# A change to a kernel

A Trainium2 kernel in raw Bass. Each change is traced through the code before it is run; then its result is given, and at the end why.

## The inputs

From the reference program:

~~~python
D_MODEL = 2048
BATCH = 1
SEQ = 256
DEPTH = 1
HEAD_DIM = 128
D_MIX = D_MODEL
RET_WIDTH = D_MIX // 2
FOX_WIDTH = D_MIX - RET_WIDTH
RET_HEADS = RET_WIDTH // HEAD_DIM
FOX_HEADS = FOX_WIDTH // HEAD_DIM
RET_CHUNK = 128
FOX_BLOCK = 128
ROPE_BASE = 10000.0
N_GROUPS = 4
EXPERTS_PER_GROUP = 8
N_EXPERTS = N_GROUPS * EXPERTS_PER_GROUP
TOP_K_FINE = 2
D_EXPERT = D_MODEL // 4
N_MOD = 6
EPS = 1e-6
IN_COLS = 4 * RET_WIDTH + 3 * FOX_WIDTH + FOX_HEADS
kernel_name = "hybrid_retention_fox_hmoe_layer"
_drawn_inputs = setup_inputs
def setup_inputs(seed: int = 0) -> dict:
    key = jax.random.key(seed)
    ks = jax.random.split(key, 24)
    f32 = jnp.float32
    dm = D_MODEL
    nrm = lambda k, shape, sc: jax.random.normal(k, shape, f32) * sc
    gain = lambda k, shape: 1.0 + 0.02 * jax.random.normal(k, shape, f32)
    w_in_main = nrm(ks[2], (DEPTH, dm, IN_COLS - FOX_HEADS), dm ** -0.5)
    w_in_forget = nrm(ks[3], (DEPTH, dm, FOX_HEADS), 0.1 * dm ** -0.5)
    return {
        "x": jax.random.normal(ks[0], (BATCH, SEQ, dm), f32),
        "c": jax.random.normal(ks[1], (BATCH, dm), f32),
        "ada_w": nrm(ks[4], (DEPTH, dm, N_MOD * dm), 0.5 * dm ** -0.5),
        "ada_b": nrm(ks[5], (DEPTH, N_MOD * dm), 0.01),
        "norm_pre_mix": gain(ks[6], (DEPTH, dm)),
        "norm_post_mix": gain(ks[7], (DEPTH, dm)),
        "w_in": jnp.concatenate([w_in_main, w_in_forget], axis=-1),
        "fox_f_bias": 2.0 + 4.0 * jax.random.uniform(ks[8], (DEPTH, FOX_HEADS), f32),
        "ret_gn_w": gain(ks[9], (DEPTH, RET_WIDTH)),
        "fox_qn_w": gain(ks[10], (DEPTH, HEAD_DIM)),
        "fox_kn_w": gain(ks[11], (DEPTH, HEAD_DIM)),
        "fox_on_w": gain(ks[12], (DEPTH, FOX_WIDTH)),
        "w_out": nrm(ks[13], (DEPTH, D_MIX, dm), D_MIX ** -0.5),
        "norm_pre_ffn": gain(ks[14], (DEPTH, dm)),
        "norm_post_ffn": gain(ks[15], (DEPTH, dm)),
        "router_coarse_w": nrm(ks[16], (DEPTH, dm, N_GROUPS), dm ** -0.5),
        "router_coarse_b": nrm(ks[17], (DEPTH, N_GROUPS), 0.01),
        "router_fine_w": nrm(ks[18], (DEPTH, dm, N_EXPERTS), dm ** -0.5),
        "router_fine_b": nrm(ks[19], (DEPTH, N_EXPERTS), 0.01),
        "w1": nrm(ks[20], (DEPTH, N_EXPERTS, dm, D_EXPERT), dm ** -0.5),
        "w3": nrm(ks[21], (DEPTH, N_EXPERTS, dm, D_EXPERT), dm ** -0.5),
        "w2": nrm(ks[22], (DEPTH, N_EXPERTS, D_EXPERT, dm), D_EXPERT ** -0.5),
    }
def setup_inputs(seed=0):
    import zlib
    import numpy as np
    out = dict(_drawn_inputs(seed))
    spreads = {}
    factors = {'norm_post_ffn': 8.0, 'router_fine_b': 2.976}
    for name, (base, spread) in spreads.items():
        noise = np.random.default_rng([zlib.crc32(name.encode()), seed]).standard_normal(out[name].shape)
        drawn = base * np.exp(spread * noise) if base else spread * noise
        out[name] = __import__('jax').numpy.asarray(drawn.astype(out[name].dtype))
    for name, factor in factors.items():
        out[name] = (out[name] * factor).astype(out[name].dtype)
    return out
~~~

## The kernel

This version passes the check below. Parts that the changes do not touch are left out, as marked.

~~~python
from contextlib import ExitStack, contextmanager
import numpy as np
import concourse.bass as bass
from concourse import mybir
F32 = mybir.dt.float32
F32R = mybir.dt.float32r
I32 = mybir.dt.int32
U32 = mybir.dt.uint32
ALU = mybir.AluOpType
ACT = mybir.ActivationFunctionType
AX_X = mybir.AxisListType.X
P = 128
S, D = 256, 2048
TT = S // P
KC = D // P
DH = 128
H = 8
HW = H * DH
CH = 512
# ... lines 20 to 22 left out
NG, EG = 4, 8
# ... lines 24 to 30 stand in the diff
EPS = 1e-6
# ... lines 32 to 44 left out
T_ONE = T_QADD + 1
# ... lines 46 to 72 left out
class Steps:
    def __init__(self, eng, sem):
        self.eng, self.sem, self.n, self.past = eng, sem, 0, 0
    def link(self, ins):
        ins.then_inc(self.sem, 1)
        self.n += 1
        self.eng.wait_ge(self.sem, self.past + self.n)
    @contextmanager
    def loop(self, i, per, count, first=0):
        n0 = self.n
        outer = self.past
        self.past = self.past + (i - first) * per if first else self.past + i * per
        yield
        assert self.n - n0 == per, (self.n - n0, per)
        self.n = n0 + per * count
        self.past = outer
def build(nc, a, table, decay_table, out):
    ctx = ExitStack()
    def sem(name):
        return ctx.enter_context(nc.semaphore(name))
# ... lines 93 to 103 left out
    bank = ctx.enter_context(nc.psum_tensor("bank", [P, 8, CH], F32))
    def at(kb, cols):
        o = int(kb * KB)
        return arena[:, o:o + cols]
    WH, WL = (rounded[n][:, :].rearrange("p (s j n) -> p s j n", s=4, j=2) for n in ("wh", "wl"))
# ... lines 109 to 114 stand in the diff
    HACC = at(112, 2 * D).rearrange("p (v n) -> p v n", v=2)
# ... lines 116 to 127 stand in the diff
    VRET, GATE, VFOX = (RAW[:, :, i * HW:(i + 1) * HW] for i in (2, 3, 6))
    ST = RAW[:, 0, 4 * HW:4 * HW + 768].rearrange("p (b n) -> p b n", b=2)
    PR = RAW[:, 0, 4 * HW + 768:5 * HW + 256].rearrange("p (b n) -> p b n", b=2)
    PRT = RAW[:, 0, 5 * HW + 256:5 * HW + 768].rearrange("p (b n) -> p b n", b=2)
    FQB = RAW[0:2 * H, 0, 5 * HW + 768:6 * HW]
    ONW = RAW[:, 1, 4 * HW:5 * HW]
    BST = RAW[:, 1, 5 * HW:5 * HW + 16 * 6].rearrange("p (u n) -> p u n", n=6)
    BAG = RAW[:, 1, 5 * HW + 128:5 * HW + 160].rearrange("p (u n) -> p u n", n=2)
# ... lines 136 to 150 stand in the diff
    YG = at(176, TT * D).rearrange("p (t d) -> p t d", t=TT)
    H2T = at(48, KC * S).rearrange("p (j s) -> p j s", j=KC)
    YACC = at(64, TT * D).rearrange("p (t d) -> p t d", t=TT)
# ... lines 154 to 168 left out
    TAB = small(TABLE)
    IDENT = TAB[:, T_ID:T_ID + P]
    ONES = TAB[:, T_ONE:T_ONE + P]
    TRI = TAB[:, T_TRI:T_TRI + P]
    IOTA = TAB[:, T_IOTA:T_IOTA + SLOTS]
    CV, CE, CA, NPRE, SH1, A1 = (small(KC) for _ in range(6))
# ... lines 175 to 190 left out
    CW = work(TT * NE).rearrange("p (t n) -> p t n", t=TT)
# ... lines 192 to 197 stand in the diff
    win_v = a["w_in"][0].rearrange("(p j) n -> p j n", j=KC)
# ... lines 199 to 209 left out
    dec_in, onw_in, hbias_in, abias_in = sem("decay_in"), sem("onw_in"), sem("hbias_in"), sem("abias_in")
    nw_in = sem("normw_in")
    hring_in = [sem(f"head_rows_in{u}") for u in range(4)]
    aring_in = [sem(f"ada_rows_in{u}") for u in range(2)]
    wr_in = [sem(f"w_unit_in{u}") for u in range(2)]
    crow_in = [sem(f"late_rows_in{u}") for u in range(2)]
    cbias_in = sem("late_bias_in")
    nw2_in = sem("norm_post_ffn_in")
# ... lines 218 to 223 left out
    arow_used, abias_used, acc_done = sem("ada_rows_used"), sem("ada_bias_used"), sem("ada_sum_done")
    mod_psum, mod_copied = sem("mod_ready"), sem("mod_copied")
# ... lines 226 to 236 stand in the diff
    qk_sq, qk_rt, rope_done, qk_norm = sem("qk_squares"), sem("qk_root"), sem("rope_done"), sem("qk_normed")
# ... lines 238 to 259 left out
    add_psum, added = sem("addend_ready"), sem("added")
# ... lines 261 to 269 stand in the diff
    @block.sync
    def _(sp):
        sp.dma_start(CV, a["c"].rearrange("b (p j) -> (b p) j", j=KC)).then_inc(c_in, 16)
        sp.dma_start(TAB, table).then_inc(tab_in, 16)
        for v in range(2):
            for u in range(4 if v == 0 else 0):
                sp.dma_start(HRING[:, u, :], ada_v[:, u, 0:D]).then_inc(hring_in[u], 16)
            with sp.Fori(1 - v, 4) as i:
                for u in range(4):
                    sp.wait_ge(hrow_used, 4 * i + (16 * v - 3) + u)
                    sp.dma_start(HRING[:, u, :], ada_v[:, bass.ds(4 * i + u, 1), v * D:(v + 1) * D]).then_inc(hring_in[u], 16)
        def win(chunk, u, first=False):
            if not first:
                sp.wait_ge(lo_done, 8 * chunk + (2 * u - 2))
# ... lines 284 to 301 stand in the diff
            ada(0, k, first=True)
        win(0, 2)
        win(0, 3)
# ... lines 305 to 336 stand in the diff
                for w in halves:
                    src = (w1_v, w3_v)[w]
                    sp.dma_start(w13[:, w], src[:, bass.ds(e, 1), 4 * u:4 * u + 4, :].rearrange("p e j n -> p (e j) n")).then_inc(er_in[u], 16)
            else:
                sp.dma_start(ER[:, u].rearrange("p (q n) -> p q n", q=2),
                             w2_v[:, bass.ds(e, 1), 2 * u - 8:2 * u - 6, :].rearrange("p e q n -> p (e q) n")).then_inc(er_in[u], 16)
        for n in range(2, 16):
            if n == 4:
                sp.wait_ge(mt_psum, 8)
            if 4 <= n < 12:
# ... lines 347 to 360 stand in the diff
            for u in range(6):
                sp.wait_ge(er_used, 6 * v + (u - 5))
                expert(e, u)
        with sp.Fori(1, NE) as e:
            expert_loop(e, e)
        sp.wait_ge(count_done, 1)
# ... lines 367 to 378 left out
    def _(act):
        st = Steps(act, s_step)
# ... lines 381 to 391 left out
        for r in range(2):
            act.dma_start(WF[:, :, r * H:(r + 1) * H], win_v[:, :, NT * HW:NT * HW + H]).then_inc(fgate_in, 16)
        act.dma_start(GNW, across(a["ret_gn_w"])).then_inc(gnw_in, 16)
# ... lines 395 to 401 stand in the diff
        for tt in range(TT):
# ... lines 403 to 405 left out
        act.activation(RS[:, 0:2], SS[:, 0:2], ACT.Sqrt, scale=1.0 / D, bias=EPSC).then_inc(xrt_done, 1)
        for g in range(8):
            act.wait_ge(xt_psum, g + 1)
            act.activation(HT[:, 2 * g:2 * g + 2, :], bank[:, g % 4, :], ACT.Copy).then_inc(xt_copied, 1)
        def high(n, gq):
            if not (isinstance(n, int) and n < 4):
                act.wait_ge(part_used, n - 3)
            if gq % 2 == 0:
                act.wait_ge(wr_in[gq // 2 % 2], (2 * n - 2 * gq) * 2 + (16 * (gq // 4) + 16))
            src = WR[:, gq // 2 % 2, 2 * (gq % 2):2 * (gq % 2) + 2, :]
            act.activation(WH[:, gq % 4], src, ACT.Copy).then_inc(hi_done, 1)
        for gq in range(4):
# ... lines 418 to 430 left out
        def iteration(it, last_gates=False):
            for b in range(2):
                for gq in range(8):
                    high(16 * it + (8 * b + gq), gq)
                    if last_gates and b == 1 and gq == 5:
                        act.wait_ge(fg_done, 1)
                        act.wait_ge(rope_done, 2)
                        act.wait_ge(ch_copied, 8)
# ... lines 439 to 457 stand in the diff
        iteration(5)
        iteration(6)
        act.wait_ge(qk_sq, 1)
# ... lines 461 to 468 stand in the diff
            t4, hp = g // 4, g % 4
            dst = QKT[:, t4, 2 * hp:2 * hp + 2, :]
            if t4 < 2:
# ... lines 472 to 479 stand in the diff
            kind, h, t = units[k]
            if kind == "ret":
                act.wait_ge(o_psum, k + 1)
                act.activation(MIX[:, :, h * DH:(h + 1) * DH], bank[:, 6 + k % 2, 0:2 * P], ACT.Copy).then_inc(o_copied, 1)
# ... lines 484 to 490 left out
        for k in range(NU + 2):
            if k < NU and units[k][0] == "fox":
                n = before("fox", k)
                act.wait_ge(lmax_done, n + 1)
# ... lines 495 to 500 stand in the diff
# ... lines 501 to 503 left out
            if 1 <= k <= NU and units[k - 1][0] == "fox":
# ... lines 505 to 509 left out
                act.activation(PRT[:, (k - 1) % 2, 0:w], bank[:, 2 + (k - 1) % 2, 0:w], ACT.Copy).then_inc(pt_copied, 1)
# ... lines 511 to 513 left out
# ... lines 514 to 520 stand in the diff
            act.wait_ge(mt_psum, g + 1)
            act.activation(MH[:, 2 * g:2 * g + 2, :], bank[:, mt_bank[g], :], ACT.Copy).then_inc(mt_copied, 1)
# ... lines 523 to 532 left out
        for n in range(4, 32):
            high(112 + n, n % 8)
# ... lines 535 to 541 stand in the diff
# ... lines 542 to 545 left out
        act.activation(RS[:, 0:2], RS[:, 2:4], ACT.Sqrt, scale=1.0 / D, bias=EPSC).then_inc(y_rt, 1)
# ... lines 547 to 569 left out
        def scalar_expert(g, b, v):
# ... lines 571 to 582 left out
            act.activation(YS[SLOTS * b:SLOTS * b + SLOTS, 0:2 * CH], bank[0:SLOTS, 4:6, :], ACT.Copy).then_inc(ye_act, 1)
# ... lines 584 to 586 left out
        def scalar_end():
            act.activation(JUNK[:, 7:8], EPSC, ACT.Sqrt)
            for tt in range(TT):
                act.wait_ge(sum_done, tt + 1)
# ... lines 591 to 598 stand in the diff
        with act.Fori(0, NP) as g:
# ... lines 600 to 607 left out
    def _(pe):
        def mm(o, l, r, start=True, stop=True):
            return pe.matmul(o, l, r, start=start, stop=stop, skip_group_check=True)
# ... lines 611 to 649 left out
        def project(it, b, first=False):
            if not first:
# ... lines 652 to 690 stand in the diff
# ... lines 691 to 696 left out
            for hh in range(2):
                for tt in range(TT):
# ... lines 699 to 710 stand in the diff
            if k >= 2:
                pe.wait_ge(st_done if units[k - 2][0] == "ret" else lmax_done, before(units[k - 2][0], k - 1))
            if kind == "ret":
                mm(sb[:, 0:S], QKT[:, 1, h, 0:P], QKT[:, 0, h, :])
                mm(sb[:, S:S + P], QKT[:, 1, h, P:S], QKT[:, 0, h, P:S]).then_inc(sc_psum, 1)
# ... lines 716 to 750 left out
        for k in range(NU + 2):
            if k < NU:
                scores(k)
            if 1 <= k <= NU:
# ... lines 755 to 762 stand in the diff
# ... lines 763 to 773 left out
        pe.wait_ge(late_row, 2)
        for cc in range(4):
            for gq in range(8):
# ... lines 777 to 799 stand in the diff
# ... lines 800 to 807 left out
        for tt in range(TT):
            pe.wait_ge(h2t_copied, 2 * tt + 2)
            pe.wait_ge(h2t_dve, 2 * tt + 2)
# ... lines 811 to 821 stand in the diff
        mm(bank[:, 4, NE:2 * NE], ONES, MK[:, 0, :], start=False)
        mm(bank[:, 4, 2 * NE:3 * NE], ONES, MK[:, 0, :], stop=False)
        mm(bank[:, 4, 2 * NE:3 * NE], ONES, MK[:, 1, :], start=False).then_inc(rank_psum, 1)
# ... lines 825 to 848 left out
        def expert(g, b):
            v = 2 * g + b
            for u in range(4):
                w13 = ER[:, u].rearrange("p (w j n) -> p w j n", w=2, j=4)
                if b == 0:
                    pe.wait_ge(xg_copied, 4 * g + (u + 1))
                pe.wait_ge(er_in[u], 32 * v + 32)
                for j in range(4):
                    for w in range(2):
                        k = 4 * u + j
                        last = mm(bank[SLOTS * w:SLOTS * w + SLOTS, 2, :], XT[:, k, SLOTS * b:SLOTS * b + SLOTS], w13[:, w, j, :],
                                  start=(k == 0), stop=(k == KC - 1))
                last.then_inc(er_used, 1)
            if b == 0:
                add_back(g)
            else:
                gather(g + 1, False)
                weights_turned(g)
                pe.wait_ge(ct_copied, g + 2)
            pe.wait_ge(hid_done, v + 1)
            pe.sem_inc(hid_seen, 1)
            for q in range(FQ):
                last = pe.transpose(bank[:, 3, q * SLOTS:(q + 1) * SLOTS],
                                    HID[SLOTS:P, :].rearrange("p (s q) -> p q s", q=FQ)[:, q, :], IDENT[SLOTS:P, SLOTS:P])
            last.then_inc(hidt_psum, 1)
            pe.wait_ge(hidt_copied, v + 1)
            pe.wait_ge(ye_act, v + 1)
            pe.wait_ge(ye_dve, v + 1)
            for q in range(FQ):
                u = 4 + q // 2
                w2t = ER[:, u].rearrange("p (q n) -> p q n", q=2)
                if q % 2 == 0:
                    pe.wait_ge(er_in[u], 16 * v + 16)
                for cc in range(2):
                    for w in range(2):
                        o = w * 2 * CH + cc * CH
                        last = mm(bank[SLOTS * w:SLOTS * w + SLOTS, 4 + cc, :], HIDT[:, q, :], w2t[:, q % 2, o:o + CH],
# ... lines 886 to 898 stand in the diff
# ... lines 899 to 908 left out
    def _(pool):
        def low(n, gq):
            pool.wait_ge(hi_done, n + 1)
            src = WR[:, gq // 2 % 2, 2 * (gq % 2):2 * (gq % 2) + 2, :]
            pool.tensor_tensor(WL[:, gq % 4], src, WH[:, gq % 4].bitcast(F32), ALU.subtract).then_inc(lo_done, 1)
# ... lines 914 to 916 left out
        def key_bias(h):
            if h >= 2:
                pool.wait_ge(sc_psum, H + 2 * h - 2)
            pool.tensor_scalar(FKB[0:16, h % 2, :], FG[0:16, :], TAB[0:16, T_SELA + h:T_SELA + h + 1],
                               TAB[0:16, T_SELB + h:T_SELB + h + 1], ALU.mult, ALU.add).then_inc(fkb_done, 1)
# ... lines 922 to 925 left out
# ... lines 926 to 937 stand in the diff
        for h in range(4, H):
            key_bias(h)
# ... lines 940 to 945 stand in the diff
            for gq in range(8):
                low(8 * c + gq, gq)
    @block.vector
    def _(dve):
        st = Steps(dve, v_step)
        tt_, ts_, stt = dve.tensor_tensor, dve.tensor_scalar, dve.scalar_tensor_tensor
        st.link(dve.memset(HACC, 0.0))
        dve.memset(ABIAS, 0.0).then_inc(zeroed, 1)
# ... lines 954 to 972 left out
        dve.sem_inc(hacc_done, 1)
# ... lines 974 to 978 left out
        for j in range(KC):
            ts_(HT[:, j, :], HT[:, j, :], A1[:, j:j + 1], SH1[:, j:j + 1], ALU.mult, ALU.add).then_inc(ht_done, 1)
        for j in range(KC):
            dve.wait_ge(hh_done, j + 1)
# ... lines 983 to 1011 stand in the diff
        st.link(ts_(z, bank[0:16, 6, 0:S], FBIAS[0:16, :], None, ALU.add))
        st.link(ts_(mn, z, -1.0, None, ALU.mult))
        tt_(az, z, mn, ALU.max).then_inc(fg_abs, 1)
# ... lines 1015 to 1020 stand in the diff
        dve.wait_ge(fg_done, 1)
        with dve.Fori(0, 2) as it, st.loop(it, ROWS + 12, 2):
            rows(it + 1)
            dve.wait_ge(ch_copied, 2 * it + 2)
            for tt in range(TT):
# ... lines 1026 to 1031 left out
                st.link(tt_(lo, lo, cos, ALU.mult))
                st.link(tt_(hi, hi, cos, ALU.mult))
                st.link(tt_(lo, lo, t2, ALU.subtract))
# ... lines 1035 to 1041 stand in the diff
        st.link(ts_(SCR, SCR, 1.0, None, ALU.add))
        st.link(dve.reciprocal(SCR, SCR))
# ... lines 1044 to 1050 stand in the diff
                x = tensor_of(it, tt)
                sq = SCR[:, tt, :].rearrange("p (h d) -> p h d", h=H)
# ... lines 1053 to 1059 stand in the diff
            for tt in range(TT):
                x = RAW[:, tt, (4 + i) * HW:(5 + i) * HW].rearrange("p (h d) -> p h d", h=H)
                r = RS[:, i * 16 + tt * H:i * 16 + tt * H + H].unsqueeze(2).to_broadcast([P, H, DH])
# ... lines 1063 to 1069 stand in the diff
            dst = QKT[:, t4, 2 * hp:2 * hp + 2, :].rearrange("p h s -> p (h s)")
            if t4 < 2:
# ... lines 1072 to 1077 stand in the diff
            kind, h, t = units[k]
            sb = bank[:, 4 + k % 2, :]
            dve.wait_ge(sc_psum, k + 1)
            if kind == "ret":
# ... lines 1082 to 1084 left out
                tt_(ST[:, k % 2, S:S + P], sb[:, S:S + P], DEC[:, h, 0:P], ALU.mult).then_inc(st_done, 1)
# ... lines 1086 to 1136 left out
        for g in range(8):
# ... lines 1138 to 1147 stand in the diff
        for cc in range(4):
            for tt in range(TT):
                yb = bank[:, 2 * cc + tt, :]
                dve.wait_ge(y_sq, 2 * cc + tt + 1)
                st.link(tt_(yb, yb, G1B[:, cc * CH:(cc + 1) * CH], ALU.mult))
# ... lines 1153 to 1159 stand in the diff
        def x1(tt):
            yg = bank[:, :, :].rearrange("p (c t) n -> p t c n", t=TT)[:, tt]
            xv = X[:, tt, :].rearrange("p (c n) -> p c n", c=4)
            stt(xv, yg, RS[:, tt:tt + 1], xv, ALU.mult, ALU.add).then_inc(x1_done, 1)
# ... lines 1164 to 1166 left out
        def h2(tt):
            dve.wait_ge(x1_rt, tt + 1)
            st.link(dve.reciprocal(RS[:, 6 + tt:7 + tt], RS[:, 6 + tt:7 + tt]))
            stt(H2[:, tt], H2[:, tt], RS[:, 6 + tt:7 + tt], by_j(SH2B), ALU.mult, ALU.add).then_inc(h2_done, 1)
# ... lines 1171 to 1238 left out
        def add_back(g, last=False):
            for n in range(8):
# ... lines 1241 to 1243 left out
                tt_(y, bank[:, 6 + n % 2, :], y, ALU.add).then_inc(added, 1)
                if last and n % 4 == 3:
                    dve.wait_ge(added, 8 * g + (n + 3))
                    dve.sem_inc(sum_done, 1)
        def vector_expert(g, b, v):
            dve.wait_ge(silu_done, v + 1)
            tt_(HID[SLOTS:P, :], SG[SLOTS:P, :], bank[SLOTS:P, 2, :], ALU.mult).then_inc(hid_done, 1)
# ... lines 1251 to 1253 left out
                add_back(g)
# ... lines 1255 to 1265 stand in the diff
        st.link(dve.tensor_reduce(JUNK[:, 4:5], bank[:, 4, 2 * NE:3 * NE], AX_X, ALU.max))
        dve.tensor_copy(icount[:, 0:1], JUNK[:, 4:5]).then_inc(count_done, 1)
# ... lines 1268 to 1273 stand in the diff
        most = dve.value_load(icount[0:1, 0:1], min_val=0, max_val=S)
        with dve.If(most > SLOTS):
            with dve.Fori(NP, ROUNDS * NP) as g:
                for b in range(2):
                    vector_expert(g, b, 2 * g + b)
# ... lines 1279 to 1285 stand in the diff
            dve.wait_ge(y2_rt, tt + 1)
            st.link(dve.reciprocal(RS[:, 10 + tt:11 + tt], RS[:, 10 + tt:11 + tt]))
            for half in range(2):
                c = slice(half * HW, (half + 1) * HW)
                stt(X[:, tt, c], YG[:, tt, c], RS[:, 10 + tt:11 + tt], X[:, tt, c], ALU.mult, ALU.add).then_inc(res_done, 1)
# ... lines 1291 to 1307 left out
~~~

## The check

Each version is built for the chip and then run in the instruction-level simulator with its race detector on. The run must end, and the outputs must be finite and agree with the reference within bounds. A version can fail by a data race, a semaphore race, a deadlock, NaN or inf, wrong values, a read of memory that it has not written, or a refusal by the build. The simulator fills memory that was never written with NaN and refuses most reads of bytes that still belong to an earlier tile.

## Change 1, to the kernel above

~~~diff
--- before.py
+++ after.py
@@ -24,7 +24,8 @@
 NE = NG * EG
 SLOTS = 64
 WARM_H2 = 3
-G2_EARLY = 12
+PW = 768
+PASSES = 7
 ROUNDS = S // SLOTS
 NP = NE // 2
 NV = ROUNDS * NE
@@ -109,6 +110,7 @@
     HH, HL, MH, ML = (rounded[n][:, :].rearrange("p (j s) -> p j s", j=KC) for n in ("hh", "hl", "mh", "ml"))
     X = at(0, TT * D).rearrange("p (t d) -> p t d", t=TT)
     MOD = at(16, 4 * D)
+    MOD_EARLY = PASSES * PW
     G1B, SH2B, SC2B, G2B = (MOD[:, i * D:(i + 1) * D] for i in range(4))
     WR = plain["w_units"][:, :].rearrange("p (u j n) -> p u j n", u=2, j=4)
     HRING = at(80, 4 * D).rearrange("p (u n) -> p u n", u=4)
@@ -116,12 +118,12 @@
     XS = at(176, TT * D).rearrange("p (t d) -> p t d", t=TT)
     HT = plain["h_columns"][:, :].rearrange("p (j s) -> p j s", j=KC)
     RAW = at(80, TT * NT * HW).rearrange("p (t n) -> p t n", t=TT)
-    ARING = at(32, 2 * 4 * CH).rearrange("p (u j n) -> p u j n", u=2, j=4)
-    ABIAS = at(171, CH)
+    ARING = at(36, 2 * 2 * PW).rearrange("p (u j n) -> p u j n", u=2, j=2)
+    ABIAS = at(172, PW)
     SCR = at(192, 2 * HW).rearrange("p (t n) -> p t n", t=TT)
-    GNW = at(28, HW)
-    AACC = at(169, CH)
-    WF = at(174, KC * 16).rearrange("p (j n) -> p j n", j=KC)
+    GNW = at(32, HW)
+    AACC = at(169, PW)
+    WF = at(136, KC * 16).rearrange("p (j n) -> p j n", j=KC)
     FG = at(175, S)
     QKT = at(137, 4 * H * S).rearrange("p (a h s) -> p a h s", a=4, h=H)
     MIX = RAW[:, :, 0:2 * HW]
@@ -136,15 +138,14 @@
     CST = RAW[:, 1, 5 * HW + 256:5 * HW + 512].rearrange("p (a u) -> p a u", a=16)
     CSQ = RAW[:, 1, 5 * HW + 512:5 * HW + 640]
     FKB = at(169, 2 * S).rearrange("p (b s) -> p b s", b=2)
-    CRING = at(32, 2 * D).rearrange("p (u n) -> p u n", u=2)
+    HALF = (4 * D - MOD_EARLY) // 2
+    late_groups = ((0, HALF - 2 * CH), (HALF - 2 * CH, CH), (HALF - CH, CH))
+    CRING = at(37, 2 * HALF).rearrange("p (u n) -> p u n", u=2)
     CC = at(171, KC * 32).rearrange("p (j m) -> p j m", m=32)
     CBIAS = at(173, CH)
     CROW = at(44, 2 * CH).rearrange("p (v n) -> p v n", v=2)
     DEC = at(192, H * S).rearrange("p (h s) -> p h s", h=H)
     NW = at(192, D)
-    GRING = at(64, 2 * D).rearrange("p (u n) -> p u n", u=2)
-    GC = at(16, KC * 32).rearrange("p (j m) -> p j m", m=32)
-    GROW = at(20, CH)
     NW2 = at(32, D)
     ER = at(80, 6 * 8 * CH).rearrange("p (u n) -> p u n", u=6)
     H2 = at(176, TT * D).rearrange("p (t j q) -> p t j q", t=TT, j=KC)
@@ -192,6 +193,7 @@
     MK = work(TT * NE).rearrange("p (t n) -> p t n", t=TT)
     RC = work(TT * 16).rearrange("p (t n) -> p t n", t=TT)
     JUNK = work(8)
+    mod_sum = bank[:, 4:6, :].rearrange("p b n -> p (b n)")[:, 0:PW]
     x_v = a["x"][0].rearrange("(t p) d -> p t d", p=P)
     out_v = out[0].rearrange("(t p) d -> p t d", p=P)
     ada_v = a["ada_w"][0].rearrange("(p j) n -> p j n", j=KC)
@@ -226,11 +228,9 @@
     hi_done, lo_done, part_used, ch_copied = (sem(n) for n in (
         "high_part_done", "low_part_done", "parts_used", "chunk_copied"))
     hh_done, hl_done, ml_done = sem("h_high_done"), sem("h_low_done"), sem("mix_low_done")
-    cc_done, late_used, late_psum, late_row, late_spread, late_copied = (sem(n) for n in (
-        "late_factors_done", "late_rows_used", "late_rows_summed", "late_sums_copied", "late_sums_spread", "late_vectors_copied"))
-    grow_in = [sem(f"g2_rows_in{u}") for u in range(2)]
-    gc_done, g_used, g_psum, g_row, g2_psum, g2_done = (sem(n) for n in (
-        "g2_factors_done", "g2_rows_used", "g2_summed", "g2_row_copied", "g2_spread", "g2_done"))
+    cc_done, late_used, late_row, late_spread, late_copied = (sem(n) for n in (
+        "late_factors_done", "late_rows_used", "late_sums_copied", "late_sums_spread", "late_vectors_copied"))
+    late_bias, g2_done = sem("late_bias_used"), sem("g2_done")
     fg_psum, fg_abs, fg_exp, fg_ln, fg_done = (sem(n) for n in (
         "forget_ready", "forget_abs", "forget_exp", "forget_ln", "forget_done"))
     gate_exp, gnw_used = sem("gate_exp"), sem("gnw_used")
@@ -261,9 +261,12 @@
     sum_done, y2_sq, y2_rt, res_done = sem("sum_done"), sem("y2_squares"), sem("y2_root"), sem("out_ready")
     units = [("ret", h, 0) for h in range(H)] + [("fox", h, t) for h in range(H) for t in range(TT)]
     NU = len(units)
-    tq_bank = (5, 1, 6, 7)
+    ADA_AT = ((0,), (1,), (), (2,), (3, 4), (5,), (6,), (7,))
+    SPREAD_AT = 1
+    LATE_AT = (5, 7, 8, 10, 11, 13, 14)
+    tq_bank = (6, 7, 2, 3)
     mt_bank = (4, 5, 6, 7, 2, 3, 4, 5)
-    late_granules = range(5, 13, 2)
+    late_granules = range(5, 17, 2)
     def before(kind, k):
         return sum(u[0] == kind for u in units[:max(k, 0)])
     block = ctx.enter_context(nc.Block())
@@ -284,18 +287,18 @@
             sp.dma_start(WR[:, u % 2], win_v[:, 4 * u:4 * u + 4, bass.ds(chunk * CH, CH)]).then_inc(wr_in[u % 2], 16)
         def ada(ps, k, first=False):
             if not first:
-                sp.wait_ge(arow_used, 4 * ps + (k - 1))
-            sp.dma_start(ARING[:, k % 2], ada_v[:, 4 * k:4 * k + 4, bass.ds(ps * CH + 2 * D, CH)]).then_inc(aring_in[k % 2], 16)
+                sp.wait_ge(arow_used, 8 * ps + (k - 1))
+            sp.dma_start(ARING[:, k % 2], ada_v[:, 2 * k:2 * k + 2, bass.ds(ps * PW + 2 * D, PW)]).then_inc(aring_in[k % 2], 16)
         def abias(ps):
             sp.wait_ge(abias_used, ps)
-            sp.dma_start(ABIAS[0:1, :], a["ada_b"][:, bass.ds(ps * CH + 2 * D, CH)]).then_inc(abias_in, 16)
+            sp.dma_start(ABIAS[0:1, :], a["ada_b"][:, bass.ds(ps * PW + 2 * D, PW)]).then_inc(abias_in, 16)
         def iteration(it):
             for k in range(8):
                 win(2 * it + k // 4, k % 4)
                 if k == 0:
-                    abias(it + 1)
-                if k % 2 == 1:
-                    ada(it + 1, k // 2)
+                    abias(it)
+                for u in ADA_AT[k]:
+                    ada(it, u)
         for u in range(2):
             win(0, u, first=True)
         for k in range(2):
@@ -305,32 +308,35 @@
         ada(0, 2)
         win(1, 0)
         ada(0, 3)
+        ada(0, 4)
         win(1, 1)
-        abias(1)
-        for k in range(4):
-            ada(1, k)
-            if k < 2:
-                win(1, 2 + k)
+        ada(0, 5)
+        win(1, 2)
+        ada(0, 6)
+        win(1, 3)
+        ada(0, 7)
         with sp.Fori(1, 7) as it:
             iteration(it)
         def wout(n):
             sp.wait_ge(lo_done, 2 * (56 + n) - 2)
             sp.dma_start(WR[:, n % 2], wout_v[:, 4 * (n % 4):4 * (n % 4) + 4, (n // 4) * CH:(n // 4 + 1) * CH]).then_inc(wr_in[n % 2], 16)
-        sp.wait_ge(arow_used, 32)
-        for n in range(KC + G2_EARLY):
-            v, j = n // KC, n % KC
-            if n == 6:
-                wout(0)
-                wout(1)
-            if n in (2, 19):
-                if n == 2:
-                    sp.wait_ge(fg_psum, KC)
-                else:
-                    sp.wait_ge(late_psum, 1)
-                sp.dma_start(CBIAS[0:P:32, :], a["ada_b"][:, (4 + v) * D:(5 + v) * D].rearrange("a (g n) -> (a g) n", g=4)).then_inc(cbias_in, 16)
+        late_col = 2 * D + MOD_EARLY
+        sp.wait_ge(arow_used, 8 * PASSES)
+        for n in range(2 * KC):
+            j, v = n // 2, n % 2
+            c = late_col + v * HALF
+            if n in (2, 16):
+                cb = late_col + (n // 16) * HALF
+                if n == 16:
+                    sp.wait_ge(late_bias, 1)
+                sp.dma_start(CBIAS[0:1, 0:HALF - 2 * CH], a["ada_b"][:, cb:cb + HALF - 2 * CH]).then_inc(cbias_in, 16)
+                sp.dma_start(CBIAS[32:96:32, :], a["ada_b"][:, cb + HALF - 2 * CH:cb + HALF].rearrange(
+                    "a (g n) -> (a g) n", g=2)).then_inc(cbias_in, 16)
+            if n in (18, 20):
+                wout((n - 18) // 2)
             if n >= 2:
                 sp.wait_ge(late_used, n - 1)
-            sp.dma_start(CRING[:, n % 2, :], ada_v[:, j, (4 + v) * D:(5 + v) * D]).then_inc(crow_in[n % 2], 16)
+            sp.dma_start(CRING[:, v, :], ada_v[:, j, c:c + HALF]).then_inc(crow_in[v], 16)
         def expert(e, u, halves=(0, 1)):
             if u < 4:
                 w13 = ER[:, u].rearrange("p (w j n) -> p w j n", w=2, j=4)
@@ -347,14 +353,8 @@
                 expert(0, (n - 4) // 2, (n % 2,))
             wout(n)
         sp.wait_ge(part_used, 8 * 18)
-        for j in range(G2_EARLY, KC):
-            n = j - G2_EARLY
-            if n >= 2:
-                sp.wait_ge(g_used, n - 1)
-            sp.dma_start(GRING[:, n % 2, :], ada_v[:, j, 5 * D:6 * D]).then_inc(grow_in[n % 2], 16)
-            if n == 1:
-                expert(0, 4)
-                expert(0, 5)
+        expert(0, 4)
+        expert(0, 5)
         sp.wait_ge(h2_done, 2)
         sp.dma_start(NW2, across(a["norm_post_ffn"])).then_inc(nw2_in, 16)
         def expert_loop(e, v):
@@ -395,7 +395,7 @@
         act.wait_ge(zeroed, 1)
         act.dma_start(HACC[0:1, 0, :], a["ada_b"][:, 0:D]).then_inc(hbias_in, 16)
         act.dma_start(HACC[0:1, 1, :], a["ada_b"][:, D:2 * D]).then_inc(hbias_in, 16)
-        act.dma_start(ABIAS[0:1, :], a["ada_b"][:, 2 * D:2 * D + CH]).then_inc(abias_in, 16)
+        act.dma_start(ABIAS[0:1, :], a["ada_b"][:, 2 * D:2 * D + PW]).then_inc(abias_in, 16)
         act.wait_ge(c_in, 16)
         act.activation(CE, CV, ACT.Exp, scale=-1.0).then_inc(ce_done, 1)
         act.wait_ge(x_in, 32)
@@ -439,19 +439,19 @@
                         act.activation(SCR, GATE, ACT.Exp, scale=-1.0).then_inc(gate_exp, 1)
                     if gq == 3:
                         chunk_copy((2 * it + (b - 1), 1 - b))
-                    if gq == 1 and b == 1:
-                        if isinstance(it, int) and it == 6:
+                    if gq == 6 and b == 0:
+                        if isinstance(it, int) and it == PASSES - 1:
                             act.wait_ge(gnw_used, 1)
-                        act.wait_ge(mod_psum, it + 1)
-                        act.activation(MOD[:, bass.ds(it * CH, CH)], bank[:, 4, :], ACT.Copy).then_inc(mod_copied, 1)
+                        mod_copy(it - 1)
+        def mod_copy(ps):
+            act.wait_ge(mod_psum, ps + 1)
+            act.activation(MOD[:, bass.ds(ps * PW, PW)], mod_sum, ACT.Copy).then_inc(mod_copied, 1)
         for b, gq in [(b, gq) for b in range(2) for gq in range(8)][4:]:
             high(8 * b + gq, gq)
-            if b == 0 and gq == 7:
+            if b == 0 and gq == 5:
                 forget()
             if b == 1 and gq == 3:
                 chunk_copy((0, 0))
-                act.wait_ge(mod_psum, 1)
-                act.activation(MOD[:, 0:CH], bank[:, 4, :], ACT.Copy).then_inc(mod_copied, 1)
         with act.Fori(1, 4) as it:
             iteration(it)
         iteration(4, last_gates=True)
@@ -461,8 +461,6 @@
         act.activation(RS[:, 0:32], SS[:, 0:32], ACT.Sqrt, scale=1.0 / DH, bias=EPSC).then_inc(qk_rt, 1)
         act.wait_ge(qk_rt, 1)
         act.dma_start(DEC, decay_table.rearrange("p (h s) -> p h s", h=H)).then_inc(dec_in, 16)
-        act.wait_ge(mod_psum, 8)
-        act.activation(MOD[:, 7 * CH:8 * CH], bank[:, 4, :], ACT.Copy).then_inc(mod_copied, 1)
         chunk_copy((13, 1))
         for g in range(0, 16, 2):
             act.wait_ge(tq_psum, g + 1)
@@ -472,8 +470,8 @@
                 act.activation(dst, bank[:, tq_bank[g % 4], :], ACT.Copy).then_inc(tq_act, 1)
             else:
                 act.activation(dst, bank[:, tq_bank[g % 4], :], ACT.Copy, scale=QKN[:, t4 - 2:t4 - 1]).then_inc(tq_act, 1)
-        for gq in range(4):
-            high(112 + gq, gq)
+            if g == 2:
+                mod_copy(PASSES - 1)
         act.wait_ge(tq_psum, 16)
         act.dma_start(ONW, across(a["fox_on_w"])).then_inc(onw_in, 16)
         def out_copy(k):
@@ -495,6 +493,8 @@
                 w = P * (units[k][2] + 1)
                 act.activation(PR[:, k % 2, 0:w], PR[:, k % 2, 0:w], ACT.Exp, bias=CST[:, 0 + units[k][2], units[k][1]:units[k][1] + 1],
                                accum_out=CST[:, 2 + units[k][2], units[k][1]:units[k][1] + 1]).then_inc(exp_done, 1)
+            if 18 <= k < 22:
+                high(112 + k - 18, k - 18)
             if k == 12:
                 act.wait_ge(st_done, 8)
                 act.dma_start(NW, across(a["norm_post_mix"])).then_inc(nw_in, 16)
@@ -514,7 +514,8 @@
         out_copy(NU - 1)
         act.wait_ge(fsq_done, 16)
         act.activation(CST[:, 8:10, 0:8], CST[:, 4:6, 0:8], ACT.Sqrt, scale=1.0 / DH, bias=EPSC).then_inc(fo_rt, 1)
-        act.wait_ge(late_psum, 2)
+        act.wait_ge(late_bias, 2)
+        act.wait_ge(late_used, 2 * KC)
         for v in range(2):
             act.activation(CROW[:, v, :], bank[:, v, :], ACT.Copy).then_inc(late_row, 1)
         for g in range(8):
@@ -535,7 +536,9 @@
             if n - 5 in late_granules:
                 i = late_granules.index(n - 5)
                 act.wait_ge(late_spread, i + 1)
-                act.activation(MOD[:, (8 + i) * CH:(9 + i) * CH], bank[:, 6 + i % 2, :], ACT.Copy).then_inc(late_copied, 1)
+                off, w = late_groups[i % 3]
+                c = MOD_EARLY + i // 3 * HALF + off
+                act.activation(MOD[:, c:c + w], bank[:, 6 + i % 2, 0:w], ACT.Copy).then_inc(late_copied, 1)
             if n == 19:
                 squares(0)
                 squares(1)
@@ -591,8 +594,6 @@
                 act.activation(XT.rearrange("p j s -> p (j s)"), YACC[:, tt, :], ACT.Square, accum_out=RS[:, 8 + tt:9 + tt]).then_inc(y2_sq, 1)
                 act.wait_ge(y2_sq, 1 + tt)
                 act.activation(RS[:, 10 + tt:11 + tt], RS[:, 8 + tt:9 + tt], ACT.Sqrt, scale=1.0 / D, bias=EPSC).then_inc(y2_rt, 1)
-        act.wait_ge(g_psum, 1)
-        act.activation(GROW, bank[:, 5, :], ACT.Copy).then_inc(g_row, 1)
         act.activation(JUNK[:, 6:7], EPSC, ACT.Copy).then_inc(ye_act, 1)
         for g4 in range(4):
             gathered(g4 + 1, g4)
@@ -652,39 +653,34 @@
                 pe.wait_ge(ch_copied, 2 * it + (b - 1))
             for gq in range(8):
                 granule(16 * it + (8 * b + gq), gq, (HH, HL), 2 * b, first and b == 0)
-                if b == 0 and gq == (7 if first else 3):
-                    spread(it, first)
-                if isinstance(it, int) and it == 6 and b == 1 and gq == 5:
-                    spread(7)
-        def spread(ps, first=False):
+                if b == 0 and gq == SPREAD_AT and not first:
+                    spread(it - 1)
+        def spread(ps):
             pe.wait_ge(acc_done, ps + 1)
-            if not first:
+            if not (isinstance(ps, int) and ps == 0):
                 pe.wait_ge(mod_copied, ps)
-            mm(bank[:, 4, :], ONES, AACC).then_inc(mod_psum, 1)
+            mm(bank[:, 4, :], ONES, AACC[:, 0:CH])
+            mm(bank[:, 5, 0:PW - CH], ONES, AACC[:, CH:PW]).then_inc(mod_psum, 1)
         for b in range(2):
             project(0, b, True)
-        with pe.Fori(1, 6) as it:
+        for b in range(2):
+            project(1, b)
+        with pe.Fori(2, 7) as it:
             for b in range(2):
                 project(it, b)
-        for b in range(2):
-            project(6, b)
         def late_row_added(n):
-            v, j = n // KC, n % KC
-            pe.wait_ge(crow_in[n % 2], 16 * (n // 2) + 16)
-            for g in range(4):
-                last = mm(bank[32 * g:32 * g + 32, v, :], CC[:, j, :], CRING[:, n % 2, g * CH:(g + 1) * CH], start=(j == 0), stop=False)
+            j, v = n // 2, n % 2
+            pe.wait_ge(crow_in[v], 16 * j + 16)
+            for g, (off, w) in enumerate(late_groups):
+                last = mm(bank[32 * g:32 * g + 32, v, 0:w], CC[:, j, :], CRING[:, v, off:off + w], start=(j == 0), stop=False)
             last.then_inc(late_used, 1)
-            if n in (KC - 1, KC + G2_EARLY - 1):
-                pe.wait_ge(cbias_in, 16 * (v + 1))
-                for g in range(4):
+            if n in (14, 2 * KC - 1):
+                pe.wait_ge(cbias_in, 32 * (v + 1))
+                for g, (off, w) in enumerate(late_groups):
                     q = slice(32 * g, 32 * g + 1)
-                    last = mm(bank[32 * g:32 * g + 32, v, :], ONES[q, 0:32], CBIAS[q, :], start=False)
-                last.then_inc(late_psum, 1)
+                    last = mm(bank[32 * g:32 * g + 32, v, 0:w], ONES[q, 0:32], CBIAS[q, 0:w], start=False, stop=False)
+                last.then_inc(late_bias, 1)
         pe.wait_ge(rope_done, 2)
-        pe.wait_ge(ch_copied, 13)
-        pe.wait_ge(cc_done, 1)
-        late_row_added(0)
-        late_row_added(1)
         for g in range(16):
             t4, hp = g // 4, g % 4
             if g >= 4:
@@ -699,12 +695,16 @@
                     o = (0, 1, 4, 5)[t4] * HW + (2 * hp + hh) * DH
                     last = pe.transpose(bank[:, tq_bank[g % 4], (2 * hh + tt) * P:(2 * hh + tt + 1) * P], RAW[:, tt, o:o + DH], IDENT)
             last.then_inc(tq_psum, 1)
-            if g % 3 == 2:
-                late_row_added(2 + g // 3)
-        pe.wait_ge(ch_copied, 14)
+            if g == 1:
+                pe.wait_ge(ch_copied, 14)
+            if g == 3:
+                spread(PASSES - 1)
+            if g in LATE_AT:
+                pe.wait_ge(cc_done, 1)
+                late_row_added(LATE_AT.index(g))
         pe.wait_ge(tq_act, 8)
         pe.wait_ge(tq_dve, 8)
-        pe.wait_ge(mod_copied, 8)
+        pe.wait_ge(mod_copied, PASSES)
         def scores(k):
             kind, h, t = units[k]
             sb = bank[:, 4 + k % 2, :]
@@ -755,8 +755,8 @@
                 turn(k - 1)
             if k >= 2:
                 values(k - 2)
-            if k < KC + G2_EARLY - 7:
-                late_row_added(7 + k)
+            if len(LATE_AT) + k < 2 * KC:
+                late_row_added(len(LATE_AT) + k)
         for g in range(8):
             if g == 0:
                 pe.wait_ge(mix_ret, 2)
@@ -777,23 +777,16 @@
                 if cc == 0:
                     pe.wait_ge(ml_done, gq + 1)
                 if cc == 3 and gq == 0:
-                    pe.wait_ge(late_copied, 4)
+                    pe.wait_ge(late_copied, 6)
                 granule(8 * (14 + cc) + gq, gq, (MH, ML), 2 * cc, False)
                 if 8 * cc + gq in late_granules:
                     i = late_granules.index(8 * cc + gq)
                     if i >= 2:
                         pe.wait_ge(late_copied, i - 1)
-                    q = slice(32 * i, 32 * i + 1)
-                    mm(bank[:, 6 + i % 2, :], ONES[q, :], CROW[q, 0, :]).then_inc(late_spread, 1)
+                    q = slice(32 * (i % 3), 32 * (i % 3) + 1)
+                    w = late_groups[i % 3][1]
+                    mm(bank[:, 6 + i % 2, 0:w], ONES[q, :], CROW[q, i // 3, 0:w]).then_inc(late_spread, 1)
         pe.wait_ge(yg_read, 2)
-        pe.wait_ge(gc_done, 1)
-        def g2_rows(n0, n1):
-            for n in range(n0, n1):
-                pe.wait_ge(grow_in[n % 2], 16 * (n // 2) + 16)
-                for g in range(4):
-                    last = mm(bank[32 * g:32 * g + 32, 5, :], GC[:, G2_EARLY + n, :], GRING[:, n % 2, g * CH:(g + 1) * CH], start=(n == 0), stop=False)
-                last.then_inc(g_used, 1)
-        g2_rows(0, 2)
         pe.wait_ge(x1_done, 2)
         warm_up(WARM_H2)
         for tt in range(TT):
@@ -811,11 +804,6 @@
             for j in range(KC):
                 last = mm(bank[:, 6 + tt, 0:36], H2T[:, j, tt * P:(tt + 1) * P], RWS[:, j, :], start=(j == 0), stop=(j == KC - 1))
             last.then_inc(lg_psum, 1)
-        g2_rows(2, KC - G2_EARLY)
-        for g in range(4):
-            q = slice(32 * g, 32 * g + 1)
-            last = mm(bank[32 * g:32 * g + 32, 5, :], ONES[q, 0:32], CROW[q, 1, :], start=False)
-        last.then_inc(g_psum, 1)
         pe.wait_ge(mk_done, 2)
         mm(bank[:, 4, 0:NE], TRI, MK[:, 0, :])
         mm(bank[:, 4, NE:2 * NE], TRI, MK[:, 1, :], stop=False)
@@ -886,13 +874,7 @@
                                   start=(q == 0), stop=(q == FQ - 1))
                 if q % 2 == 1:
                     last.then_inc(er_used, 1)
-        pe.wait_ge(g_row, 1)
-        for g, b in enumerate((2, 3, 6, 7)):
-            q = slice(32 * g, 32 * g + 1)
-            last = mm(bank[:, b, :], ONES[q, :], GROW[q, :])
-        last.then_inc(g2_psum, 1)
         gather(0, True)
-        pe.wait_ge(g2_done, 2)
         with pe.Fori(0, NP) as g:
             for b in range(2):
                 expert(g, b)
@@ -926,12 +908,10 @@
         def ret_gate(t):
             pool.wait_ge(ret_scaled, H * (t + 1))
             pool.tensor_tensor(MIX[:, t, 0:HW], MIX[:, t, 0:HW], GATE[:, t], ALU.mult).then_inc(mix_ret, 1)
-        pool.wait_ge(mod_psum, 8)
+        pool.wait_ge(mod_psum, PASSES)
         pool.wait_ge(fg_done, 1)
         key_bias(0)
         key_bias(1)
-        for gq in range(4):
-            low(8 * 14 + gq, gq)
         key_bias(2)
         key_bias(3)
         pool.wait_ge(bn_inv, 1)
@@ -940,6 +920,9 @@
             ret_scale((h - 4) // 2, range(4 * (h % 2), 4 * (h % 2) + 4))
             if h % 2 == 1:
                 ret_gate((h - 4) // 2)
+            if h >= 6:
+                for gq in range(2 * h - 12, 2 * h - 10):
+                    low(8 * 14 + gq, gq)
         for gq in range(4, 8):
             low(8 * 14 + gq, gq)
         with pool.Fori(15, 18) as c:
@@ -983,29 +966,23 @@
             dve.wait_ge(fg_psum, j + 1)
             tt_(HL[:, j, :], HT[:, j, :], HH[:, j, :].bitcast(F32), ALU.subtract).then_inc(hl_done, 1)
         def rows(ps, first=False):
-            for k in range(4):
-                dve.wait_ge(aring_in[k % 2], 32 * ps + (16 * (k // 2) + 16))
-                for jj in range(4):
-                    src = AACC
-                    if k == 0 and jj == 0:
-                        dve.wait_ge(abias_in, 16 * ps + 16)
-                        if not first:
-                            dve.wait_ge(mod_psum, ps)
-                        src = ABIAS
-                    ins = stt(AACC, ARING[:, k % 2, jj, :], CA[:, 4 * k + jj:4 * k + jj + 1], src, ALU.mult, ALU.add)
-                    if jj < 3:
-                        st.link(ins)
-                        if k == 0 and jj == 0:
-                            dve.sem_inc(abias_used, 1)
-                    else:
-                        ins.then_inc(arow_used, 1)
-                        dve.wait_ge(arow_used, 4 * ps + (k + 1))
-                        if k == 3:
-                            dve.sem_inc(acc_done, 1)
-        ROWS = 12
+            for k in range(8):
+                dve.wait_ge(aring_in[k % 2], 64 * ps + (16 * (k // 2) + 16))
+                src = AACC
+                if k == 0:
+                    dve.wait_ge(abias_in, 16 * ps + 16)
+                    if not first:
+                        dve.wait_ge(mod_psum, ps)
+                    src = ABIAS
+                st.link(stt(AACC, ARING[:, k % 2, 0, :], CA[:, 2 * k:2 * k + 1], src, ALU.mult, ALU.add))
+                if k == 0:
+                    dve.sem_inc(abias_used, 1)
+                stt(AACC, ARING[:, k % 2, 1, :], CA[:, 2 * k + 1:2 * k + 2], AACC, ALU.mult, ALU.add).then_inc(arow_used, 1)
+                dve.wait_ge(arow_used, 8 * ps + (k + 1))
+            dve.sem_inc(acc_done, 1)
+        ROWS = 8
         def tensor_of(it, tt):
             return RAW[:, tt, bass.ds(it * HW, HW)].rearrange("p (h d) -> p h d", h=H)
-        rows(0, True)
         z, az, lnv = SCR[0:16, 0, 3 * S:4 * S], SCR[0:16, 0, 0:S], SCR[0:16, 0, 2 * S:3 * S]
         one, mn = SCR[0:16, 1, 0:S], SCR[0:16, 1, S:2 * S]
         dve.wait_ge(fg_psum, KC)
@@ -1015,6 +992,7 @@
         dve.wait_ge(fg_abs, 1)
         st.link(ts_(mn, z, 0.0, None, ALU.min))
         st.link(dve.memset(one, 1.0))
+        rows(0, True)
         dve.wait_ge(fg_ln, 1)
         st.link(tt_(z, mn, lnv, ALU.subtract))
         dve.tensor_tensor_scan(FG[0:16, :], one, z, 0.0, ALU.mult, ALU.add).then_inc(fg_done, 1)
@@ -1035,7 +1013,7 @@
                 st.link(tt_(hi, hi, t1, ALU.add))
         dve.sem_inc(rope_done, 1)
         dve.sem_inc(rope_done, 1)
-        with dve.Fori(2, 5) as it, st.loop(it - 2, ROWS, 3):
+        with dve.Fori(2, 4) as it, st.loop(it - 2, ROWS, 2):
             rows(it + 1)
         dve.wait_ge(gate_exp, 1)
         dve.wait_ge(gnw_in, 16)
@@ -1044,7 +1022,7 @@
         st.link(tt_(GATE, GATE, SCR, ALU.mult))
         st.link(tt_(GATE, GATE, GNW.unsqueeze(1).to_broadcast([P, TT, HW]), ALU.mult))
         dve.sem_inc(gnw_used, 1)
-        rows(6)
+        rows(5)
         with dve.Fori(4, 6) as it, st.loop(it - 4, 4, 2):
             dve.wait_ge(ch_copied, 2 * it + 2)
             for tt in range(TT):
@@ -1053,7 +1031,7 @@
                 st.link(tt_(sq, x, x, ALU.mult))
                 st.link(dve.tensor_reduce(SS[:, bass.ds((it - 4) * 16 + tt * H, H)], sq, AX_X, ALU.add))
         dve.sem_inc(qk_sq, 1)
-        rows(7)
+        rows(6)
         dve.wait_ge(qk_rt, 1)
         st.link(dve.reciprocal(RS, RS))
         for i in range(2):
@@ -1063,7 +1041,6 @@
                 st.link(tt_(x, x, r, ALU.mult))
         st.link(ts_(QKN[:, 0:1], QKN[:, 0:1], QK_SCALE, None, ALU.mult))
         dve.sem_inc(qk_norm, 1)
-        dve.tensor_copy(CC, CA.unsqueeze(2).to_broadcast([P, KC, 32])).then_inc(cc_done, 1)
         for g in range(1, 16, 2):
             dve.wait_ge(tq_psum, g + 1)
             t4, hp = g // 4, g % 4
@@ -1072,6 +1049,9 @@
                 dve.tensor_copy(dst, bank[:, tq_bank[g % 4], :]).then_inc(tq_dve, 1)
             else:
                 ts_(dst, bank[:, tq_bank[g % 4], :], QKN[:, t4 - 2:t4 - 1], None, ALU.mult).then_inc(tq_dve, 1)
+            if g == 3:
+                dve.wait_ge(mod_psum, PASSES)
+                dve.tensor_copy(CC, CA.unsqueeze(2).to_broadcast([P, KC, 32])).then_inc(cc_done, 1)
         ts_(FQB, FG[0:16, :], TAB[0:16, T_QMUL:T_QMUL + 1], TAB[0:16, T_QADD:T_QADD + 1], ALU.mult, ALU.add).then_inc(fqb_done, 1)
         dve.wait_ge(dec_in, 16)
         def first(k):
@@ -1138,10 +1118,10 @@
             dve.wait_ge(mt_copied, g + 1)
             tt_(ML[:, 2 * g:2 * g + 2, :].rearrange("p j s -> p (j s)"), bank[:, mt_bank[g], :],
                 MH[:, 2 * g:2 * g + 2, :].bitcast(F32).rearrange("p j s -> p (j s)"), ALU.subtract).then_inc(ml_done, 1)
-        dve.wait_ge(mod_copied, 8)
+        dve.wait_ge(mod_copied, PASSES)
         dve.wait_ge(nw_in, 16)
         stt(G1B, G1B, 0.0, NW, ALU.add, ALU.mult).then_inc(nw_used, 1)
-        dve.wait_ge(late_copied, 4)
+        dve.wait_ge(late_copied, 2)
         dve.wait_ge(nw_in, 32)
         stt(SC2B, SC2B, 1.0, NW, ALU.add, ALU.mult).then_inc(nw_used, 1)
         dve.wait_ge(nw_used, 2)
@@ -1153,7 +1133,6 @@
         dve.tensor_reduce(RS[:, 2:4], SS[:, 0:8].rearrange("p (t c) -> p t c", t=TT), AX_X, ALU.add).then_inc(yg_done, 1)
         dve.wait_ge(yg_done, 1)
         dve.wait_ge(yg_done, 1)
-        dve.tensor_copy(GC, CA.unsqueeze(2).to_broadcast([P, KC, 32])).then_inc(gc_done, 1)
         dve.wait_ge(y_rt, 1)
         st.link(dve.reciprocal(RS[:, 0:2], RS[:, 0:2]))
         by_j = lambda row: row.rearrange("p (q j) -> p j q", j=KC)
@@ -1255,11 +1234,6 @@
             dve.wait_ge(er_used, 6 * v + 6)
             dve.tensor_copy(YS[SLOTS * b:SLOTS * b + SLOTS, 2 * CH:4 * CH], bank[SLOTS:P, 4:6, :].rearrange("p b n -> p (b n)")).then_inc(ye_dve, 1)
         gather_matrix(0)
-        dve.wait_ge(g2_psum, 1)
-        dve.wait_ge(nw2_in, 16)
-        for n, b in enumerate((2, 6)):
-            c = slice(n * HW, (n + 1) * HW)
-            tt_(G2B[:, c], bank[:, b:b + 2, :].rearrange("p b n -> p (b n)"), NW2[:, c], ALU.mult).then_inc(g2_done, 1)
         for r in range(1, ROUNDS):
             last = ts_(SLOT[:, :, r * NE:(r + 1) * NE], SLOT[:, :, 0:NE], -float(r * SLOTS), None, ALU.add)
         st.link(last)
@@ -1268,6 +1242,9 @@
         dve.memset(SELT, 0.0).then_inc(ct_copied, 1)
         dve.memset(YACC[:, 0, :], 0.0).then_inc(added, 1)
         dve.memset(YACC[:, 1, :], 0.0).then_inc(added, 1)
+        dve.wait_ge(late_copied, 6)
+        dve.wait_ge(nw2_in, 16)
+        tt_(G2B, G2B, NW2, ALU.mult).then_inc(g2_done, 1)
         with dve.Fori(0, NP) as g:
             for b in range(2):
                 vector_expert(g, b, 2 * g + b)
@@ -1279,7 +1256,7 @@
             add_back(ROUNDS * NP, last=True)
         with dve.Else():
             add_back(NP, last=True)
-        dve.wait_ge(g2_done, 2)
+        dve.wait_ge(g2_done, 1)
         for tt in range(TT):
             st.link(tt_(YG[:, tt, :], YACC[:, tt, :], G2B, ALU.mult))
         for tt in range(TT):
~~~

### Trace

1. The diff, hunk by hunk.
 - Constants: `G2_EARLY` goes; `PW = 768`, `PASSES = 7`.
 - Layout: `MOD_EARLY` = 5376 columns; `ARING` at 36, `ABIAS` at 172, `AACC` at 169, `GNW` at 32, `WF` at 136, `CRING` at 37. `GRING`, `GC`, `GROW` go.
 - `mod_sum`: banks 4-5. Semaphores `late_psum`, `grow_in`, `gc_done`, `g_used`, `g_psum`, `g_row` and `g2_psum` go; `late_bias` is new.
 - Tables: `ADA_AT`, `LATE_AT`, `tq_bank`, `late_granules`.
 - SP: eight ada units per pass, a late loop of 32 half rows, `expert(0,4)` and `expert(0,5)` alone.
 - ACT: `mod_copy`, `forget()` earlier, `high(112..115)` inside the unit loop, late copies.
 - PE: `spread` into two banks, late rows, late spreads, g2 removed.
 - Pool: `low` for 112..115 moved.
 - DVE: `rows` with 8 units, `rows(0)` later, `CC` later, G2B product later.

2. Addresses, in KiB per partition. `MOD` is 16-48; early columns end at 16+21 = 37. `ARING` is 3072 floats, 36-48. `GNW` 32-36. `AACC` 169-172, `ABIAS` 172-175, `FG` 175-176. `RAW` is 56 KiB, 80-136; `WF` 136-137; `QKT` 137-169. HALF = 1408, so `CRING` is 37-48. These abut without gaps being crossed, except overlaps reused over time, taken below.

3. Does a `MOD` pass overwrite something live? Pass ps covers 16+3ps to 19+3ps. Pass 4 ends at 31, below `GNW`. Pass 5 is 31-34, and ACT copies it at it = 6 after `act.wait_ge(gnw_used, 1)`. Pass 6 is 34-37 and meets `ARING` at 36-37; `mod_copy(6)` waits `mod_psum` 7, which follows `acc_done` 7, after the last ring read. Closed.

4. Ring counts. Each slot gets 4 DMAs per pass, so 64 per pass: `64 * ps + (16 * (k // 2) + 16)` gives 16, 64 for ps=0 k=0, 7, and 448 for ps=6 k=7. SP waits `8 * ps + (k - 1)`: ps=1 k=0 needs 7, the previous k=6 in slot 0. One DMA per slot is in flight. Passes on DVE: 0; 1, 2 in the first loop; 3, 4 in `Fori(2, 4)`; 5; 6. Each has 8 `st.link`, matching `ROWS = 8`. The unlinked second `stt` is followed by a wait on `arow_used`.

5. Does the start deadlock? SP stops at `ada(0, 2)` until `arow_used` 1, and DVE reaches `rows(0)` only after `fg_psum` KC. By then all four units of chunk 0 are issued. `forget()` at gq=5 needs `fg_abs`, which DVE gives before `rows(0)`. `win(1, 0)` needs `lo_done` 6, whose high parts 0..5 precede `forget()`. `win(1, 2)` needs 10, served by `win(1, 0)`. The body of `forget` is left out; its printed partner `fg_ln` is awaited after `rows(0)`, and `fg_done` is awaited by ACT only at iteration 4.

6. Steady state, it=1. PE `spread(0)` sits after granule 17 and needs `acc_done` 1, all of whose units precede the SP loop. ACT `mod_copy(0)` follows high part 22. SP's `ada(1, 2)` needs `arow_used` 9, hence `rows(1)` and `mod_psum` 1; chunk 2 is fully issued at k=3 first. At it=5, `ada(5, 2)` needs 41, thus `rows(5)` behind `gate_exp`; that comes in iteration 4, whose windows are all issued. At it=6, `ada(6, 2)` needs 49, behind `ch_copied` 12, an ACT copy at b=0 gq=3, fed by windows already issued. `mod_copy(5)` needs `spread(5)`, with `acc_done` 6 from `rows(5)`. No cycle.

7. Two-bank sum. `spread` waits `mod_copied` ps before overwriting. The increment is on the second matmul; the Trainium skill's TensorE page says MATMULs complete in program order, so bank 4 is covered too. `AACC` is rewritten only after `mod_psum`. 512 and 256 columns each fit one bank.

8. Transposes in banks 6, 7, 2, 3. Bank 6's forget value was read before `rope_done`. Banks 2, 3 hold the last chunk; `if g == 1: pe.wait_ge(ch_copied, 14)` precedes g=2. `spread(6)` after g=3 uses banks 4, 5; scores wait `mod_copied` 7. ACT waits for it only after its g=2 copy, and PE needs nothing newer to issue it. `CC` (171-173) overlaps `AACC` and `ABIAS`, and DVE waits `mod_psum` 7; Pool does the same before `FKB`.

9. Late rows. Seven indices in the transposes, then `7 + k` up to k=24 gives n=31. v = n % 2, j = n // 2, and `16 * j + 16` matches one DMA per j per ring. Bias for v=0 is added at n=14, for v=1 at n=31. `CBIAS` receives two DMAs, wait 32(v+1), and the refill at n=16 waits `late_bias` 1. PE needs only n ≤ 14 for that. `CBIAS` 173-175 overlaps old `ABIAS`, ordered by `arow_used` 56. Banks 0, 1 are free after `ch_copied` 14.

10. All late matmuls have `stop=False`. Is the sum incomplete? The Trainium skill's PSUM page says `last_mm` has no observable effect, and `mm` passes `skip_group_check=True`. ACT waits `late_used` 32 and `late_bias` 2. Its copy reads columns 384-511 of partitions 0-31 and partitions 96-127 too: first-matmul flags clear bits, not data, so projection values from the earlier chunks are there. They go to `CROW` cells never read, since spreads use `0:w` and q at 0, 32, 64.

11. `CROW` (44-48) overlaps `CRING`, reads finished at `late_used` 32, and `MOD`. Copies: i=0..3 fill 37-44; i=4 fills 44-46, `CROW` v=0, whose last reader i=2 is done; i=5 fills 46-48 after its own spread. Copy i=4 and spread i=5 touch different halves. SC2B needs columns to 6143; i=1 ends at 6272, so `late_copied` 2 suffices.

12. Late spreads at granules 5..15, copies at n=10..20. Spread i waits for copy i-2 at n=6+2i, whose high part needs granules only through 2+2i. Banks 6, 7 were emptied: `ml_done` 6 precedes granule 5. At cc=3 PE waits `late_copied` 6.

13. Moved parts 112..115. SP issues `wout(0)` and `wout(1)` at n=18, 20, reachable by PE k≈12; required `wr_in` 464 = 448+16 agrees. Pool h=6 waits for ACT k=18, 19; `key_bias(7)` is needed only at unit 22. h=7 waits for k=20, 21, needing `key_bias(6)`, done. No cycle.

14. g2 removal. PE loses `g2_done`; it guarded DVE reads of banks that no longer occur. YE matmuls into bank 4 wait `hid_done`, which follows DVE's count reduction. G2B (40-48) is multiplied after `late_copied` 6 and `nw2_in`; the end waits `g2_done` 1. ER units 4, 5 (144-176) load after `part_used` 144, past all readers of `CC` and `CBIAS`.

15. No fault was found. The riskiest access is the late `MOD` copies over `CROW`, closed by `late_spread, i + 1`; next is the wide PSUM copy of cleared but written columns. The forecast is a pass, with residual risk in left-out waits.

Verdict before the run: it passes the check (chance of passing: 82 in 100).

### Result

The version passed the check.

## Why change 1 passed

A near version deadlocked:

~~~text
DeadlockException: Deadlock detected!
simulate(): machine quiescent with 21 timeline(s) still parked — deadlock:
  core 0 I-1094: parked on SemWait { wait: SyncWait { sync_type: semaphore, id: 181, ant_name: Some("max_done"), wait_mode: sem_ge_imm, wait_value: Some(5), wait_reg: None }, receive_overhead_ns: 8 }
  core 0 I-2615: parked on SemWait { wait: SyncWait { sync_type: semaphore, id: 178, ant_name: Some("key_bias_done"), wait_mode: sem_ge_imm, wait_value: Some(3), wait_reg: None }, receive_overhead_ns: 29 }
[cut]
~~~

From that version to this one:

~~~diff
--- before.py
+++ after.py
@@ -333,6 +333,6 @@
                 sp.dma_start(CBIAS[32:96:32, :], a["ada_b"][:, cb + HALF - 2 * CH:cb + HALF].rearrange(
                     "a (g n) -> (a g) n", g=2)).then_inc(cbias_in, 16)
-            if n in (20, 22):
-                wout((n - 20) // 2)
+            if n in (18, 20):
+                wout((n - 18) // 2)
             if n >= 2:
                 sp.wait_ge(late_used, n - 1)
@@ -913,6 +913,4 @@
         key_bias(0)
         key_bias(1)
-        for gq in range(4):
-            low(8 * 14 + gq, gq)
         key_bias(2)
         key_bias(3)
@@ -923,4 +921,7 @@
             if h % 2 == 1:
                 ret_gate((h - 4) // 2)
+            if h >= 6:
+                for gq in range(2 * h - 12, 2 * h - 10):
+                    low(8 * 14 + gq, gq)
         for gq in range(4, 8):
             low(8 * 14 + gq, gq)
~~~

It holds because Pool no longer waits for ACT's rounding parts before making the key biases that ACT needs to reach those parts. The change moves `high(112 + k - 18, k - 18)` into ACT's unit loop, at k = 18 to 21. In the near version Pool still ran `low(8 * 14 + gq, gq)` right after `key_bias(1)`, so it needed `hi_done` 113, which ACT gives only at k = 18.

The message fits. `key_bias_done` 3 is the bias of head 2, first needed at unit 12; the parked wait is likely PE's. `max_done` 5 is ACT's wait at that unit, since `before("fox", 12)` is 4. ACT needs unit 12's scores, PE needs `key_bias(2)`, Pool needs ACT at k = 18. Pool's own wait is not in the printed part, so that edge comes from the code.

Here `if h >= 6:` places parts 112 and 113 after `key_bias(6)`, and 114 and 115 after `key_bias(7)`. ACT reaches k = 19 with biases up to head 5 and k = 21 with head 6; `key_bias(7)` is first needed at unit 22. Before the change the old Pool order was safe, because ACT made those four parts ahead of its unit loop. The deciding rule, in-order waits forming a cycle, comes from the code and the message.

The trace in hindsight. The forecast was right, and step 13 decided it: it placed `key_bias(6)` and `key_bias(7)` against ACT's k = 18 to 21 and found no cycle. Its "k≈12" is an estimate: `wout(1)` follows the wait for `late_used` 18, which PE meets with row 17 at k = 10. Step 15 ranked the `MOD` copies over `CROW` as riskiest, whereas the near run broke at the Pool order. Step 5 rests on the left-out body of `forget`; the place of `gate_exp` that step 6 uses is printed, under `if last_gates and b == 1 and gq == 5:`. The pass settles these waits in the simulator only; a chip run is not run.

To carry over. When one engine's producing instructions move later in its loop, find the consumer's place in the other engine's in-order stream, and check that nothing behind that consumer is needed for the producer to reach its new trip.
